# A change to a kernel

A Trainium2 kernel in raw Bass. Each change is traced through the code before it is run; then its result is given, and at the end why.

## The inputs

From the reference program:

~~~python
D_MODEL = 1024
BATCH = 1
SEQ = 1024
DEPTH = 1
MEM_LEN = 256
EPS = 1e-6
GM_GROUPS = 8
GM_GROUP_DIM = D_MODEL // GM_GROUPS
GM_WIDTH = GM_GROUPS * GM_GROUP_DIM
GM_CHUNK = 128
SSD_INNER = 2 * D_MODEL
SSD_HEAD_DIM = 64
SSD_HEADS = SSD_INNER // SSD_HEAD_DIM
SSD_GROUPS = 4
SSD_HPG = SSD_HEADS // SSD_GROUPS
SSD_STATE = 128
SSD_CONV = 4
SSD_CHUNK = 128
SSD_XBC = SSD_INNER + 2 * SSD_GROUPS * SSD_STATE
X_HEADS = 4
X_HEAD_DIM = D_MODEL // X_HEADS
FFN_DIM = 2816
FFN_CONV = 3
N_BRANCH = 2
IN_SIZES = (GM_WIDTH, GM_WIDTH, SSD_INNER, SSD_XBC, SSD_HEADS, D_MODEL, D_MODEL)
IN_COLS = sum(IN_SIZES)
kernel_name = "hybrid_gmlp_ssd_memxattn_convffn"
~~~

The reference program's inputs, by name, type and shape:

~~~text
x: float32 [1, 1024, 1024]
mem: float32 [1, 256, 1024]
norm_pre_mix: float32 [1, 1024]
norm_post_mix: float32 [1, 1024]
norm_pre_mem: float32 [1, 1024]
norm_mem_kv: float32 [1, 1024]
norm_post_mem: float32 [1, 1024]
norm_pre_ffn: float32 [1, 1024]
norm_post_ffn: float32 [1, 1024]
w_in: float32 [1, 1024, 9248]
gm_v_norm: float32 [1, 1024]
gm_w_s: float32 [1, 8, 128, 128]
gm_b_s: float32 [1, 8, 128]
ssd_conv_w: float32 [1, 4, 3072]
ssd_conv_b: float32 [1, 3072]
ssd_dt_bias: float32 [1, 32]
ssd_a_log: float32 [1, 32]
ssd_d: float32 [1, 32]
ssd_norm: float32 [1, 2048]
w_branch_a: float32 [1, 1024, 1024]
w_branch_b: float32 [1, 2048, 1024]
w_out: float32 [1, 1024, 1024]
xa_w_q: float32 [1, 1024, 1024]
xa_w_kv: float32 [1, 1024, 2048]
xa_w_o: float32 [1, 1024, 1024]
ffn_w_up: float32 [1, 1024, 5632]
ffn_conv_w: float32 [1, 3, 5632]
ffn_conv_b: float32 [1, 5632]
ffn_w_down: float32 [1, 2816, 1024]
~~~

## The kernel

This version passes the check below. Parts that the changes do not touch are left out, as marked.

~~~python
import concourse.bass as bass
from concourse import mybir
from contextlib import ExitStack
F32 = mybir.dt.float32
F32R = mybir.dt.float32r
ALU = mybir.AluOpType
ACT = mybir.ActivationFunctionType
AX = mybir.AxisListType
P = 128
SEQ = 1024
DM = 1024
KT = DM // P
NT = SEQ // P
HALF = 512
MEM = 256
# ... lines 16 to 19 left out
XG = HPG * HD // P
# ... lines 21 to 25 left out
FFN_TILES = 22
FFN_CONV = 3
FFN_STEPS = FFN_TILES // 2
XH = 4
XHD = 256
SSD_TILES = 16
# ... lines 32 to 45 stand in the diff
NORM_TILES = [8, 2, 8, 8]
NORM_T0 = [0, 8, 10, 18]
NORM_H0 = [0, 8, 9, 17]
NORM_G0 = [0, 16, 24, 40]
PRE_X, PRE_MEM_TOK, PRE_MEM, PRE_FFN = range(4)
def trunk(nc, a, out):
    ctx = ExitStack()
# ... lines 53 to 56 left out
    with ctx:
        def sb(name, shape, dt=F32, c=ctx):
            return c.enter_context(nc.sbuf_tensor(name, shape, dt))
        def sem(name):
            return ctx.enter_context(nc.semaphore(name))
        act_hi = sb("act_hi", [P, KT, SEQ], F32R)
        act_lo = sb("act_lo", [P, KT, SEQ], F32R)
        w_raw = sb("w_raw", [P, 2, 1024])
        w_hi = sb("w_hi", [P, 2, 1024], F32R)
        w_lo = sb("w_lo", [P, 2, 1024], F32R)
        ident = sb("ident", [P, P])
        tri = sb("tri", [P, P])
        after = sb("after", [P, P])
# ... lines 70 to 136 left out
        ssd.close()
        base.close()
        mixp = ExitStack()
        r2 = sb("r2", [P, NT, DM], c=mixp)
        r1 = sb("r1", [P, NT, DM], c=mixp)
        bs_bc = sb("bs_bc", [P, 8, P], c=mixp)
        junk2 = sb("junk2", [P, DM], c=mixp)
        y_in = sb("y_in", [P, 3, 4 * HALF], c=mixp)
        gate_in = sb("gate_in", [P, 3, SEQ], c=mixp)
        g_tmp = sb("g_tmp", [P, 2, HALF], c=mixp)
        mixp.close()
# ... lines 148 to 160 stand in the diff
        junk3 = sb("junk3", [P, DM], c=memp)
        bank_junk3 = sb("bank_junk3", [P, HALF], c=memp)
        memp.close()
        att = ExitStack()
        q_t = sb("q_t", [P, 2, SEQ], c=att)
        prob = sb("prob", [P, NT, MEM], c=att)
# ... lines 167 to 171 left out
        att.close()
        post2 = ExitStack()
        post_gain2 = sb("post_gain2", [P, DM], c=post2)
        junk4 = sb("junk4", [P, DM], c=post2)
# ... lines 176 to 190 left out
        bank = [ctx.enter_context(nc.psum_tensor(f"bank{i}", [P, HALF], F32)) for i in range(8)]
        w_in = [sem(f"w_in{i}") for i in range(2)]
        w_hi_done = sem("w_hi_done")
        w_split = sem("w_split")
        w_begun = sem("w_begun")
        sp_held = sem("sp_held")
        held = sem("held")
        masks = sem("masks")
        x_in = [sem(f"x_in{i}") for i in range(4)]
        rows_in, dt_cp, ws_in, dt_in = sem("rows_in"), sem("dt_cp"), sem("ws_in"), sem("dt_in")
        c_tr, c_ev = sem("c_tr"), sem("c_ev")
        n_sq, n_var, n_rt, n_xs = sem("n_sq"), sem("n_var"), sem("n_rt"), sem("n_xs")
        n_xa = sem("n_xa")
        n_tr, n_hi, n_lo = sem("n_tr"), sem("n_hi"), sem("n_lo")
        dt_w, dt_mm, dt_dve, dt_act, dt_cum, dt_exp = [sem(f"dt_{n}") for n in ("w", "mm", "dve", "act", "cum", "exp")]
        z_mm, z_ev, t_mm, t_ev, cv, sl, xt, xe = [sem(n) for n in ("z_mm", "z_ev", "t_mm", "t_ev", "cv", "sl", "xt", "xe")]
        g_mm, g_ev = sem("g_mm"), sem("g_ev")
        g_st = [sem(f"g_st{i}") for i in range(2)]
        y_st = sem("y_st")
        gc = sem("group_consts")
        xd_s, sk, rh, seg, ex, cb, sc, xdd_s = [sem(n) for n in ("xd_done", "skip_done", "rh", "seg", "ex", "cb", "sc", "xdd_done")]
        yd, yo, st, pv, yy, sq, ysv, ysr, ys, yt, ye = [sem(n) for n in ("yd", "yo", "st", "pv", "yy", "sq", "ysv", "ysr", "ys", "yt", "ye")]
        v_mm, v_ev, v_sq, v_var, v_rt, v_sc = [sem(n) for n in ("v_mm", "v_ev", "v_sq", "v_var", "v_rt", "v_sc")]
        gate_ld = [sem(f"gate_ld{i}") for i in range(3)]
        m_mm, m_ev, b_cp = [sem(n) for n in ("m_mm", "m_ev", "b_cp")]
        bs_in = sem("bs_in")
        b_mm, b_ev, b_hi, b_lo = [sem(n) for n in ("b_mm", "b_ev", "b_hi", "b_lo")]
        y_ld = [sem(f"y_ld{i}") for i in range(3)]
# ... lines 219 to 224 stand in the diff
        out_st = sem("out_st")
        o_xp = sem("o_xp")
        NORMS = (PRE_MEM, PRE_FFN)
        FIRST_ORDER = (0, 2, 1, 3)
        LEAD = 1
# ... lines 230 to 232 left out
        def yth(g, k):
            return g * NT + (k + Y_LEAD)
        LAST = GROUPS - 1
        GC = 9
        def y_half(h):
# ... lines 238 to 273 stand in the diff
                    if ready and t % 4 == 0:
# ... lines 275 to 281 stand in the diff
        SPLITS += [(p, kt, h * HALF, HALF) for p in (1, 2, 3) for h in range(2) for kt in range(KT)]
        def splits_done(p, h, kt):
            return kt + 1 if p == 0 else 8 + 16 * (p - 1) + 8 * h + kt + 1
        def split_source(k):
            p, kt, c0, n = SPLITS[k]
# ... lines 287 to 291 left out
            if p == 2:
                return r2[:, c0 // P:c0 // P + 4, kt * P:(kt + 1) * P]
# ... lines 294 to 300 left out
        def _(sp):
# ... lines 302 to 308 left out
            def load(i, slot, src, dst=None):
                if not (isinstance(i, int) and i < 2):
                    sp.wait_ge(w_split, i - 1)
                if not isinstance(i, int):
                    sp.sem_inc(sp_held, 1)
                sp.dma_start(w_raw[:, slot, :] if dst is None else dst, src).then_inc(w_in[slot], 16)
            def channel_tile(w, col):
                return w[:, bass.ds(col, P)].rearrange("(k p) c -> p k c", p=P)
            def token_tile(w, part, col):
                return w[2 * part * P:2 * (part + 1) * P, bass.ds(col, HALF)].rearrange("(k p) c -> p k c", p=P)
            def raw(slot, k):
                return w_raw[:, slot, :].rearrange("p (k c) -> p k c", k=k)
# ... lines 321 to 325 left out
            def ssd_loads(g, start=0):
                for j in range(start, SSD_TILES):
                    i = g * SSD_TILES + j
                    if j < 4:
                        load(i, j % 2, token_tile(win, j, Z_OFF + g * HALF), raw(j % 2, 2))
                    else:
                        load(i, j % 2, channel_tile(win, ssd_cols(g)[j - 4]), raw(j % 2, KT))
# ... lines 333 to 340 stand in the diff
                for j in range(8):
                    load(i0 + j, j % 2, channel_tile(w, j * P), raw(j % 2, KT))
# ... lines 343 to 353 stand in the diff
            def up_loads(i, step, pair):
                col = step * 2 * P + pair * P
                load(i, 0, channel_tile(up, col), raw(0, KT))
                load(i + 1, 1, channel_tile(up, col + FFN_TILES * P), raw(1, KT))
            def down_loads(i, step):
                rows_v = down[bass.ds(step * 2 * P, 2 * P), :].rearrange("(k p) c -> p k c", p=P)
                for n in range(2):
                    load(i + n, n, rows_v[:, :, n * HALF:(n + 1) * HALF], raw(n, 2))
# ... lines 362 to 381 left out
        def _(pool):
# ... lines 383 to 394 left out
            def split(i, slot, loads):
                pool.wait_ge(w_begun, i + LEAD)
                pool.wait_ge(w_in[slot], loads * 16)
                if not isinstance(i, int):
                    pool.sem_inc(held, 1)
                nc.gpsimd.tensor_scalar(w_hi[:, slot, :], w_raw[:, slot, :], 1.0, 1.0, ALU.mult, ALU.mult).then_inc(w_hi_done, 1)
                pool.wait_ge(w_hi_done, i + 1)
                nc.gpsimd.tensor_tensor(w_lo[:, slot, :], w_raw[:, slot, :], w_hi[:, slot, :].bitcast(F32),
                                        ALU.subtract).then_inc(w_split, 1)
# ... lines 404 to 436 left out
            for t in range(POOL_ADDS):
                pool.wait_ge(o_y, 1 + t + 1)
                nc.gpsimd.tensor_tensor(r1[:, t, :], r1[:, t, :], r2[:, t, :], ALU.add).then_inc(o_xp, 1)
        @block.tensor
        def _(pe):
            pe.sem_inc(yd, LEAD)
            pe.sem_inc(w_begun, LEAD)
# ... lines 444 to 448 left out
            def norm_transposes(u, src, free=None, halves=None):
                tiles = NORM_TILES[u]
                per = min(4, tiles)
                for h in range(tiles // per) if halves is None else halves:
                    if u < PRE_MEM:
                        pe.wait_ge(n_xs, NORM_T0[u] + per * (h + 1))
                    else:
                        pe.wait_ge(n_xs, NORM_T0[PRE_MEM] + 4 * (u - PRE_MEM) + 2 * (h + 1))
                        pe.wait_ge(n_xa, 4 * (u - PRE_MEM) + 2 * (h + 1))
                    for kt in range(KT):
                        q = h * KT + kt
                        if q >= 8 or q >= 4 and u == PRE_MEM_TOK:
                            pe.wait_ge(n_lo, NORM_G0[u] + q - 3)
                        elif free:
                            free(q)
                        for i in range(per):
                            m = nc.tensor.transpose(bank[norm_bank(u, q)][:, i * P:(i + 1) * P],
                                                    src[:, h * per + i, kt * P:(kt + 1) * P], ident[:, :])
                        m.then_inc(n_tr, 1)
            for h in range(2):
                norm_transposes(PRE_X, x_tok, lambda q: pe.wait_ge(c_ev, 4), [h])
# ... lines 470 to 512 left out
            def gate_half(g, q):
                j = 10 + q // 2
                if q % 2 == 0:
                    pe.wait_ge(w_split, g * SSD_TILES + (j + 1))
# ... lines 517 to 520 left out
                channels_half(j % 2, q % 2, q % 2, q % 2 == 0).then_inc(g_mm, 1)
            def to_tokens(g, idx):
                pe.wait_ge(sl, nth(g, 6, idx + 1))
                for h in range(2):
                    q = 2 * idx + h
                    pe.wait_ge(xe, nth(g, 10, max(0, q - 3)))
                    for i in range(4):
                        c = 4 * h + i
                        src = b_t if idx == XG else conv
                        m = nc.tensor.transpose(bank[4 + q % 4][:, i * P:(i + 1) * P], src[:, c * P:(c + 1) * P], ident[:, :])
                    m.then_inc(xt, 1)
            def ssd_group(g):
                def z_free(t):
                    pe.wait_ge(ye, yth(g, t + 1) - NT)
                for part in range(4):
                    pe.wait_ge(w_split, g * SSD_TILES + (part + 1))
                    tokens_tile(part % 2, part, z_mm, free=z_free)
                for idx in range(6):
                    pe.wait_ge(w_split, g * SSD_TILES + (4 + idx + 1))
                    for h in range(2):
# ... lines 541 to 545 left out
                        channels_half(idx % 2, h, b, h == 0).then_inc(t_mm, 1)
# ... lines 547 to 581 left out
            for n in range(2):
# ... lines 583 to 587 left out
                for part in range(4):
                    pe.wait_ge(w_split, W_V + 4 * n + part + 1)
                    tokens_tile(part % 2, part, v_mm, free=v_free)
            def mix(g):
                for h in range(2):
                    q = 2 * g + h
                    if q >= 4:
                        pe.wait_ge(m_ev, 2 * (q - 4) + 1)
# ... lines 596 to 600 left out
            def branch_tile(part, j, i):
                pe.wait_ge(w_split, W_BRANCH + i + 1)
                for h in range(2):
                    r = 16 * part + 2 * j + h
                    if r < 4:
                        pe.wait_ge(v_ev, 8 + r + 1)
                    elif r < 20:
                        pe.wait_ge(b_cp, r - 3)
                    else:
                        pe.wait_ge(b_ev, 2 * (r - 4 - 16) + 1)
                    def ready(kt, part=part, h=h):
                        if j == 0 and (part or h == 0):
                            pe.wait_ge(b_lo, splits_done(part, h, kt))
                    channels_half(i % 2, h, r % 4, h == 0, before=ready).then_inc(b_mm, 1)
                    if part == 0 and r >= 8:
                        if r == 8:
                            pe.wait_ge(v_sc, 8)
                        mix(r - 8)
# ... lines 619 to 636 stand in the diff
                    def free(t, n=n):
                        if n:
                            pe.wait_ge(o_ev, 16 * u + t + 1)
                            pe.wait_ge(o_sq, 16 * u + t + 1)
                        else:
                            free0(t)
                    def ready(kt, h, n=n):
                        if n == 0 and u == 0:
                            pe.wait_ge(b_lo, splits_done(3, h, kt))
                        elif n == 0 and h == 0:
                            pe.wait_ge(s_lo, kt + 1)
                    for part in range(4 - 2 * n):
                        pe.wait_ge(w_split, i0 + 4 * n + part + 1)
                        tokens_tile(part % 2, part, o_mm, free=free, ready=ready)
                pe.wait_ge(w_split, i0 + 7)
                for t in range(NT + OUT_LAG):
                    if t < NT:
                        m = tokens_block(0, 2, t, t, begins=t == 0)
                        if t == NT - 1:
                            m.then_inc(w_begun, 1)
                    if t == OUT_LAG:
                        pe.wait_ge(w_split, i0 + 8)
                    if t >= OUT_LAG:
                        tokens_block(1, 3, t - OUT_LAG, t - OUT_LAG).then_inc(o_mm, 1)
            def mix_banks(t):
# ... lines 662 to 691 stand in the diff
                    b = 4 + t // 2
                    if h and t % 2 == 0:
                        pe.wait_ge(p_ev, 4 * (h - 1) + t // 2 + 1)
                    for d in range(2):
                        m = nc.tensor.matmul(bank[b][:, (t % 2) * MEM:(t % 2 + 1) * MEM], q_t[:, d, t * P:(t + 1) * P],
                                             k_t[:, 2 * h + d, :], start=d == 0, stop=d == 1)
                    if t % 2:
                        m.then_inc(s_mm, 1)
                if h + 1 < XH:
                    queries(h + 1)
# ... lines 702 to 709 left out
                for q in range(4):
                    d, half = q // 2, q % 2
# ... lines 712 to 715 left out
            out_product(1, W_O, lambda t: pe.wait_ge(p_ev, 16) if t >= 4 else pe.wait_ge(q_ev, 16))
            norm_transposes(PRE_FFN, r2, banks_read(1), [0])
            def first_products():
                for half in range(2):
                    if half:
                        norm_transposes(PRE_FFN, r2, halves=[1])
                    for w in range(2):
                        pe.wait_ge(w_split, W_FFN + (w + 1))
                        def ready(kt, half=half, w=w):
                            if w == 0:
                                pe.wait_ge(n_lo, NORM_G0[PRE_FFN] + 8 * half + kt + 1)
                        channels_half(w, half, 2 * w + half, half == w, before=ready).then_inc(f_mm, 1)
            def up_products(i, u):
                for w in range(2):
                    pe.wait_ge(w_split, i + (w + 1))
                    for half in range(2):
                        b = 2 * w + half
                        if isinstance(u, int) and u == 1:
                            pe.wait_ge(f_ev, FIRST_ORDER.index(b) + 1)
                        else:
                            pe.wait_ge(f_ev, u * 4 + (b - 3))
                        channels_half(w, half, b, half == 0).then_inc(f_mm, 1)
            def down_block(step, r, n, t, f0, begins=False):
                pe.wait_ge(d_ad, step * 16 + (r + 1))
                for k in range(2):
                    fh, fl = (x[:, f0 + k, t * P:(t + 1) * P] for x in (f_hi, f_lo))
                    wh, wl = (w[:, n, k * HALF:(k + 1) * HALF] for w in (w_hi, w_lo))
                    for j, (x, w) in enumerate(((fh, wh), (fh, wl), (fl, wh))):
                        m = nc.tensor.matmul(bank[4 + r % 4][:, :], x, w, start=k == 0 and j == 0,
                                             stop=k == 1 and j == 2)
                        if begins and k == 0 and j == 0:
                            m.then_inc(w_begun, 1)
                m.then_inc(d_mm, 1)
            def down_products(i, step):
                pe.wait_ge(f_l, step * 2 + 2)
                for n in range(2):
                    pe.wait_ge(w_split, i + (n + 1))
# ... lines 753 to 766 left out
            for r, (n, t) in enumerate(LAST_ORDER):
                if t == 0:
                    pe.wait_ge(w_split, W_LAST + 7 + n)
                down_block(last, r, n, t, 2, r == 0)
        @block.scalar
        def _(act):
            A = nc.scalar.activation
# ... lines 774 to 777 left out
            def row_load(dst, src):
                act.dma_start(dst, src).then_inc(rows_in, 16)
# ... lines 780 to 787 left out
            def square(u, t, src, jk):
                if NORM_T0[u] + t:
                    act.wait_ge(n_sq, NORM_T0[u] + t)
                A(jk[:, :], src[:, t, :], ACT.Square, accum_out=stat[:, t:t + 1]).then_inc(n_sq, 1)
            def root(u, t, n=1):
                act.wait_ge(n_var, 2 * (NORM_H0[u] + t) + 2)
                A(stat_s[:, t:t + n], stat_r[:, t:t + n], ACT.Sqrt).then_inc(n_rt, 1)
            def norm_high(u, gain0, q, hi=act_hi):
                per = min(4, NORM_TILES[u]) * P
                h, kt = q // KT, q % KT
                act.wait_ge(n_tr, NORM_G0[u] + q + 1)
                A(hi[:, kt, h * per:(h + 1) * per], bank[norm_bank(u, q)][:, 0:per], ACT.Copy,
                  scale=consts[:, 3, gain0 + kt:gain0 + kt + 1]).then_inc(n_hi, 1)
# ... lines 801 to 822 left out
            def ssd_group(g):
# ... lines 824 to 831 left out
                for idx in range(6):
                    for h in range(2):
# ... lines 834 to 838 left out
                        A(xbc_raw[:, idx % 2, CONV - 1 + h * HALF:CONV - 1 + (h + 1) * HALF],
                          bank[2 * (idx % 2) + h][:, :], ACT.Copy).then_inc(t_ev, 1)
# ... lines 841 to 847 left out
                def y_square(c):
                    act.wait_ge(yy, nth(g, 32, 4 * c + 4))
                    act.wait_ge(sq, nth(g, 8, c))
                    A(sq_junk[:, :], xs[:, c, :], ACT.Square, accum_out=stat[:, c:c + 1]).then_inc(sq, 1)
                for c in range(NT):
                    for h in range(2):
                        act.wait_ge(seg, g * 16 + (2 * c + h + 1))
                        act.wait_ge(yd, nth(g, 8, c))
                        A(scores[:, h, :], bank[4 + h][:, :], ACT.Exp).then_inc(ex, 1)
# ... lines 857 to 861 left out
                A(stat_s[:, :], stat_r[:, :], ACT.Sqrt).then_inc(ysr, 1)
# ... lines 863 to 868 left out
            act.wait_ge(n_lo, NORM_G0[1])
# ... lines 870 to 875 left out
            def gate_load(k):
                if k >= 11:
                    act.wait_ge(b_ev, 4 * (k - 11) + 4)
                elif k >= 3:
                    act.wait_ge(m_ev, 4 * (k - 3) + 4)
                act.dma_start(gate_in[:, k % 3, :], gates_dram[(16, 8, 0)[k // 8] + k % 8]).then_inc(gate_ld[k % 3], 16)
            def y_load(m):
                if m >= 3:
                    act.wait_ge(b_lo, 2 * (m - 3) + 2 if m < 7 else 12)
                if m < 4:
                    src = ssd_dram[2 * m:2 * m + 2].rearrange("j p t -> p j t")
                else:
                    h, k = (m - 4) // 2, 8 + 4 * (m % 2)
                    src = ssd_dram[k:k + 4, :, h * HALF:(h + 1) * HALF].rearrange("j p t -> p j t")
                act.dma_start(y_in[:, m % 3, :].rearrange("p (j t) -> p j t", j=2 if m < 4 else 4), src).then_inc(y_ld[m % 3], 16)
            def high(k):
# ... lines 892 to 895 left out
                if p == 0:
                    act.wait_ge(w_begun, W_V + 4 + kt // 2 + 2 + LEAD)
                else:
                    act.wait_ge(b_mm, 16 * p - 1 + c0 // HALF)
                if p == 2:
                    act.wait_ge(m_ev, 32)
                if p == 3:
                    act.wait_ge(b_ev, 32 + 2 * (2 * kt + c0 // HALF) + 2)
                A(split_part(k, act_hi), split_source(k), ACT.Copy).then_inc(b_hi, 1)
# ... lines 905 to 908 left out
            def v_evac(n):
                for t in range(NT):
                    act.wait_ge(v_mm, 8 * n + t + 1)
                    A(r2[:, t, n * HALF:(n + 1) * HALF], bank[t][:, :], ACT.Gelu_apprx_tanh).then_inc(v_ev, 1)
# ... lines 913 to 920 left out
            for t in range(NT):
# ... lines 922 to 924 left out
                A(junk2[:, :], r2[:, t, :], ACT.Square, accum_out=stat[:, t:t + 1]).then_inc(v_sq, 1)
            act.wait_ge(v_var, 2)
            A(stat_s[:, :], stat_r[:, :], ACT.Sqrt).then_inc(v_rt, 1)
            y_load(5)
            y_load(6)
            def branch_evac(r):
                act.wait_ge(b_mm, r + 1)
                A(r1[:, r // 2, (r % 2) * HALF:(r % 2 + 1) * HALF], bank[r % 4][:, :], ACT.Copy).then_inc(b_cp, 1)
# ... lines 933 to 943 left out
            for k in range(10, 18):
                gate_load(k)
            for k in range(24, 32):
                high(k)
            gate_load(18)
# ... lines 949 to 955 stand in the diff
                square(PRE_MEM_TOK, t, mem_tok, junk2)
            root(PRE_MEM_TOK, 0, 2)
# ... lines 958 to 969 stand in the diff
                act.wait_ge(p_ev, 16)
                for kt in range(KT):
                    A(act_hi[:, kt, :], src[:, kt, :], ACT.Copy).then_inc(s_hi, 1)
            def bank_square(u, n, t, jk):
                act.wait_ge(o_mm, 16 * u + 8 * n + t + 1)
# ... lines 975 to 978 left out
                A(jk, bank[t][:, :], ACT.Square, accum_out=(stat_n, stat)[n][:, t:t + 1]).then_inc(o_sq, 1)
# ... lines 980 to 984 left out
            def pre_square(u, t, jk):
                act.wait_ge(o_x, 8 * u + t + 1)
                square(NORMS[u], t, r1, jk)
            def post_root(u, t):
                act.wait_ge(o_var, 17 * u + 2 * t + 3)
                A(stat_s[:, t:t + 1], stat_r[:, t:t + 1], ACT.Sqrt).then_inc(o_rt, 1)
            def pre_scale(u, t):
                act.wait_ge(n_rt, NORM_H0[NORMS[u]] + t + 1)
                A(r2[:, t, :], r1[:, t, :], ACT.Copy, scale=stat_s[:, t:t + 1]).then_inc(n_xa, 1)
            def post_norm(u, jk, bank_jk):
                for t in range(NT):
                    bank_square(u, 1, t, bank_jk)
                    if t >= 3:
                        root(NORMS[u], t - 3)
                    if t >= 2:
                        pre_square(u, t - 2, jk)
                    post_root(u, t)
                    if t >= 3 and t % 2:
                        pre_scale(u, t - 3)
            def first_highs(u, gain0, jk):
                for q in range(8):
                    if q == 0:
                        root(NORMS[u], NT - 3)
                    if q == 4:
                        pre_scale(u, NT - 2)
                    if 1 <= q < 3:
                        pre_square(u, NT - 3 + q, jk)
# ... lines 1012 to 1028 stand in the diff
            for h in range(XH):
                for t in range(NT):
                    act.wait_ge(a_mx, 5 * h + 5)
                    if h:
                        act.wait_ge(a_tr, 4 * h)
                    A(prob[:, t, :], bank[4 + t // 2][:, (t % 2) * MEM:(t % 2 + 1) * MEM], ACT.Exp,
# ... lines 1035 to 1037 left out
                for q in range(4):
                    act.wait_ge(p_mm, 4 * h + q + 1)
                    A(r2[:, 2 * h + q // 2, (q % 2) * HALF:(q % 2 + 1) * HALF], bank[4 + q][:, :], ACT.Copy).then_inc(p_ev, 1)
            split_highs(r2)
# ... lines 1042 to 1047 left out
            def raw_evac(u, b, first=False):
                if not first:
                    act.wait_ge(f_cv, u * 7 + (-4 if b < 2 else -1))
                A(up_raw[:, b // 2, FFN_CONV - 1 + (b % 2) * HALF:FFN_CONV - 1 + (b % 2 + 1) * HALF],
                  bank[b][:, :], ACT.Copy).then_inc(f_ev, 1)
            def gated(u, step, p):
                act.wait_ge(f_cv, u * 7 + 3)
                A(up_a[:, :], up_a[:, :], ACT.Gelu_apprx_tanh).then_inc(f_gl, 1)
# ... lines 1056 to 1058 left out
                A(f_hi[:, p, :], up_a[:, :], ACT.Copy).then_inc(f_h, 1)
# ... lines 1060 to 1066 left out
            act.wait_ge(n_lo, NORM_G0[PRE_FFN] + 16)
# ... lines 1068 to 1079 left out
            for t in range(NT):
                act.wait_ge(d_ad, 4 + 16 * last + LAST_ORDER.index((1, t)) + 1)
                act.wait_ge(o_sq, 32 + t)
                A(junk5[:, :], r2[:, t, :], ACT.Square, accum_out=stat[:, t:t + 1]).then_inc(o_sq, 1)
                act.wait_ge(o_var, 34 + 2 * t + 2)
                A(stat_s[:, t:t + 1], stat_r[:, t:t + 1], ACT.Sqrt).then_inc(o_rt, 1)
        @block.vector
        def _(dve):
# ... lines 1088 to 1094 left out
            def variance(u, t, n=1, between=None):
                dve.wait_ge(n_sq, NORM_T0[u] + t + n)
                s = slice(t, t + n)
                V.tensor_scalar(stat_v[:, s], stat[:, s], 1.0 / DM, EPS, ALU.mult, ALU.add).then_inc(n_var, 1)
                if between:
                    between()
                dve.wait_ge(n_var, 2 * (NORM_H0[u] + t) + 1)
                V.reciprocal(stat_r[:, s], stat_v[:, s]).then_inc(n_var, 1)
            def scale(u, t, src, dst):
                dve.wait_ge(n_rt, NORM_H0[u] + (0 if u == PRE_MEM_TOK else t) + 1)
                V.tensor_scalar(dst[:, t, :], src[:, t, :], stat_s[:, t:t + 1], None, ALU.mult).then_inc(n_xs, 1)
            def norm_low(u, gain0, q, hi=act_hi, lo=act_lo):
# ... lines 1107 to 1109 left out
                dve.wait_ge(n_hi, NORM_G0[u] + q + 1)
                V.scalar_tensor_tensor(out=lo[:, kt, s], in0=bank[norm_bank(u, q)][:, 0:per],
                                       scalar=consts[:, 3, gain0 + kt:gain0 + kt + 1], in1=hi[:, kt, s].bitcast(F32),
                                       op0=ALU.mult, op1=ALU.subtract).then_inc(n_lo, 1)
# ... lines 1114 to 1124 left out
            V.tensor_tensor(dtw_lo[:, :, :], dtw[:, :, :], dtw_hi[:, :, :].bitcast(F32), ALU.subtract).then_inc(dt_w, 1)
# ... lines 1126 to 1172 left out
            def ssd_group(g):
# ... lines 1174 to 1200 left out
                def token_evac(idx):
                    for h in range(2):
                        q = 2 * idx + h
                        dve.wait_ge(xt, g * 10 + (q + 1))
                        src = bank[4 + q % 4][:, :].rearrange("p (c d) -> p c d", d=P)
                        dst = b_tok[:, 4 * h:4 * h + 4, :] if idx == XG else xs[:, 4 * h:4 * h + 4, idx * P:(idx + 1) * P]
                        V.tensor_copy(dst, src).then_inc(xe, 1)
# ... lines 1208 to 1269 left out
            def low(k):
                dve.wait_ge(b_hi, k + 1)
                V.tensor_tensor(split_part(k, act_lo), split_source(k), split_part(k, act_hi).bitcast(F32),
                                ALU.subtract).then_inc(b_lo, 1)
# ... lines 1274 to 1276 left out
            V.tensor_scalar(stat_v[:, :], stat[:, :], 1.0 / DM, EPS, ALU.mult, ALU.add).then_inc(v_var, 1)
# ... lines 1278 to 1280 left out
            for t in range(NT):
                V.tensor_scalar(r2[:, t, :], r2[:, t, :], stat_s[:, t:t + 1], None, ALU.mult).then_inc(v_sc, 1)
            dve.wait_ge(bs_in, 16)
            def mix(g):
                for h in range(2):
# ... lines 1286 to 1288 left out
                    V.scalar_tensor_tensor(out=out_q, in0=bank[4 + q % 4][:, :].rearrange("p (c t) -> p c t", t=P),
                                           scalar=consts[:, 3, 32 + g:33 + g],
                                           in1=bs_bc[:, g, :].unsqueeze(1).to_broadcast([P, 4, P]),
                                           op0=ALU.mult, op1=ALU.add).then_inc(m_ev, 1)
                    dve.wait_ge(gate_ld[g % 3], 16 * (g // 3 + 1))
                    dve.wait_ge(m_ev, 2 * q + 1)
                    V.tensor_tensor(out_q, out_q, gate_in[:, g % 3, h * HALF:(h + 1) * HALF].rearrange("p (c t) -> p c t", t=P),
                                    ALU.mult).then_inc(m_ev, 1)
            for g in range(6):
                mix(g)
            for k in range(8, 16):
                low(k)
            mix(6)
# ... lines 1302 to 1307 stand in the diff
                s = slice(h * HALF, (h + 1) * HALF)
                gate = gate_in[:, k % 3, s]
                dve.wait_ge(b_mm, 16 + q + 1)
                dve.wait_ge(gate_ld[k % 3], 16 * (k // 3 + 1))
                if q < 16:
# ... lines 1313 to 1320 left out
                    V.tensor_tensor(r1[:, j, s], r1[:, j, s], g_tmp[:, h, :], ALU.add).then_inc(b_ev, 1)
                if q == 17:
                    variance(PRE_MEM_TOK, 0, 2)
                    for t in range(2):
                        scale(PRE_MEM_TOK, t, mem_tok, mem_tok)
# ... lines 1326 to 1331 stand in the diff
                        low(i)
            def out_evac(u, n, t, gain):
                dve.wait_ge(o_sq, 16 * u + 8 * n + t + 1)
                s = slice(n * HALF, (n + 1) * HALF)
                V.tensor_tensor(r2[:, t, s], bank[t][:, :], gain[:, s], ALU.mult).then_inc(o_ev, 1)
            def first_stats(u):
                dve.wait_ge(o_sq, 16 * u + 8)
                V.tensor_scalar(stat_w[:, :], stat_n[:, :], 1.0 / DM, EPS, ALU.mult, ALU.add).then_inc(o_var, 1)
            def post_var(u, t, between):
                dve.wait_ge(o_sq, 16 * u + 8 + t + 1)
                dve.wait_ge(o_var, 17 * u + 2 * t + 1)
                V.scalar_tensor_tensor(out=stat_v[:, t:t + 1], in0=stat[:, t:t + 1], scalar=1.0 / DM,
# ... lines 1344 to 1352 left out
            def post_norm(u, gain):
                first_stats(u)
                for t in range(NT):
                    post_var(u, t, lambda: out_evac(u, 1, t, gain))
                    if t >= 2:
                        variance(NORMS[u], t - 2, between=lambda: residual(u, t - 1))
                    elif t:
                        residual(u, t - 1)
                    if t >= 3 and t % 2 == 0:
                        scale(NORMS[u], t - 3, r1, r2)
            dve.wait_ge(gain_in, 16)
            for t in range(NT):
                out_evac(0, 0, t, post_gain)
            dve.wait_ge(xr_in, 16)
            post_norm(0, post_gain)
            def norm_lows(u, gain0):
                residual(u, NT - 1)
                scale(NORMS[u], NT - 3, r1, r2)
                for q in range(16):
                    if q == 4:
                        scale(NORMS[u], NT - 1, r1, r2)
                    if q < 2:
                        variance(NORMS[u], NT - 2 + q)
                    norm_low(NORMS[u], gain0, q)
            norm_lows(0, 8)
            for h in range(XH):
                for b in range(4):
                    dve.wait_ge(s_mm, 4 * h + b + 1)
                    V.tensor_reduce(out=a_max[:, 2 * b:2 * b + 2], in_=bank[4 + b][:, :].rearrange("p (t m) -> p t m", m=MEM),
                                    axis=AX.X, op=ALU.max).then_inc(a_mx, 1)
# ... lines 1383 to 1392 left out
            for kt in range(KT):
                dve.wait_ge(s_hi, kt + 1)
                V.tensor_tensor(act_lo[:, kt, :], r2[:, kt, :], act_hi[:, kt, :].bitcast(F32), ALU.subtract).then_inc(s_lo, 1)
# ... lines 1396 to 1401 left out
            V.memset(r2[:, :, :], 0.0).then_inc(o_y, 1)
# ... lines 1403 to 1423 left out
            def low_pair(u, p):
                dve.wait_ge(f_h, u + 1)
                V.tensor_tensor(f_lo[:, p, :], up_a[:, :], f_hi[:, p, :].bitcast(F32), ALU.subtract).then_inc(f_l, 1)
# ... lines 1427 to 1458 left out
            def last_norm(t):
# ... lines 1460 to 1462 left out
                if t >= POOL_ADDS:
                    dve.wait_ge(o_y, 1 + t + 1)
                    V.tensor_tensor(r1[:, t, :], r1[:, t, :], r2[:, t, :], ALU.add).then_inc(o_x, 1)
            def last_var(t):
                dve.wait_ge(o_sq, 32 + t + 1)
                V.tensor_scalar(stat_v[:, t:t + 1], stat[:, t:t + 1], 1.0 / DM, EPS, ALU.mult, ALU.add).then_inc(o_var, 1)
# ... lines 1469 to 1503 left out
~~~

## The check

Each version is built for the chip and then run in the instruction-level simulator with its race detector on. The run must end, and the outputs must be finite and agree with the reference within bounds. A version can fail by a data race, a semaphore race, a deadlock, NaN or inf, wrong values, a read of memory that it has not written, or a refusal by the build. The simulator fills memory that was never written with NaN and refuses most reads of bytes that still belong to an earlier tile. The race detector takes semaphore waits and drains, with what follows from them, as order. Queue order serves between TensorE's matmuls and transposes, except in the row-tile case below; on another engine it does not order a compute instruction's write after an earlier compute instruction's read, whatever the distance. It also counts as data races, when nothing orders them, two engines on one PSUM bank and 32-partition quadrant, reads included; two matmuls from different row tiles of one tiling mode into one bank and quadrant; and two Pool instructions in which different Q7 cores both read or both write the same 16 partitions, the cores being counted from each operand's start partition. A wait on an engine's compute instruction covers its earlier compute instructions. Most reads of SBUF or PSUM bytes last written under another tensor's name are refused, padding included.

## Change 1, to the kernel above

~~~diff
--- before.py
+++ after.py
@@ -32,14 +32,14 @@
 W_SSD = 0
 W_V = W_SSD + GROUPS * SSD_TILES
 W_BRANCH = W_V + 8
-W_OUT = W_BRANCH + 32
+W_OUT = W_BRANCH + 24
 W_VM = W_OUT + 8
-W_Q = W_VM + 8
+W_Q = W_VM + 4
 W_O = W_Q + 8
 W_FFN = W_O + 8
 FFN_W = 6
-BRANCH_A = ["a0", "a1", "a2", "k0", "k1", "a3", "k2", "k3", "a4", "k4", "a5", "k5", "a6", "k6", "k7", "a7"]
-BRANCH_A = [(name[0] == "k", int(name[1])) for name in BRANCH_A]
+KV_TILES = 12
+KV_AFTER = {2: range(0, 3), 3: range(3, 6), 4: range(6, 8), 5: range(8, 10), 6: range(10, 12)}
 W_LAST = W_FFN - 2 + (FFN_STEPS - 1) * FFN_W
 LAST_ORDER = [(n, t - 3 * n) for t in range(NT + 3) for n in range(2) if 0 <= t - 3 * n < NT]
 POOL_ADDS = 6
@@ -148,13 +148,18 @@
         keep.close()
         later = ExitStack()
         pad = sb("ws_t_place", [P, 8, P], c=later)
+        kvw = ExitStack()
+        mem_tok = sb("mem_tok", [P, 2, DM], c=kvw)
+        kv_raw = sb("kv_raw", [P, 2, 1024], c=kvw)
+        kv_hi = sb("kv_hi", [P, 2, 1024], F32R, kvw)
+        kv_lo = sb("kv_lo", [P, 2, 1024], F32R, kvw)
+        kvw.close()
         r2_ = sb("r2_place", [P, NT, DM], c=later)
         r1_ = sb("r1_place", [P, NT, DM], c=later)
         kv = ExitStack()
         v_tok = sb("v_tok", [P, 2, DM], c=kv)
         k_t = sb("k_t", [P, 8, MEM], c=kv)
         memp = ExitStack()
-        mem_tok = r2_[:, 0:2, :]
         mem_hi = sb("mem_hi", [P, KT, MEM], F32R, memp)
         mem_lo = sb("mem_lo", [P, KT, MEM], F32R, memp)
         post_gain = sb("post_gain", [P, DM], c=memp)
@@ -219,6 +224,8 @@
         s_hi, s_lo = sem("s_hi"), sem("s_lo")
         o_mm, o_ev, o_sq, o_var, o_rt, o_y, o_x = [sem(n) for n in ("o_mm", "o_ev", "o_sq", "o_var", "o_rt", "o_y", "o_x")]
         gain_in, xr_in, mem_in = sem("gain_in"), sem("xr_in"), sem("mem_in")
+        kv_in = [sem(f"kv_in{i}") for i in range(2)]
+        kv_begun, kv_h, kv_l = sem("kv_begun"), sem("kv_h"), sem("kv_l")
         k_mm, k_ev = sem("k_mm"), sem("k_ev")
         q_mm, q_ev, s_mm, a_mx, a_ex, a_pn, a_tr, a_te, p_mm, p_ev = [sem(n) for n in ("q_mm", "q_ev", "s_mm", "a_mx", "a_ex", "a_pn", "a_tr", "a_te", "p_mm", "p_ev")]
         f_mm, f_ev, f_cv, f_gl, f_h, f_l, d_mm, d_ad = [sem(n) for n in ("f_mm", "f_ev", "f_cv", "f_gl", "f_h", "f_l", "d_mm", "d_ad")]
@@ -238,36 +245,36 @@
             return zs[:, 4 * h:4 * h + 4, :].rearrange("p a b -> p (a b)").rearrange("p (j c t) -> p j c t", j=XG, c=4)
         def bc(ap, shape):
             return ap.unsqueeze(2).to_broadcast(shape)
-        def wcols(slot, k):
-            return w_hi[:, slot, k * P:(k + 1) * P], w_lo[:, slot, k * P:(k + 1) * P]
+        RING = (w_hi, w_lo, w_begun)
+        KV_RING = (kv_hi, kv_lo, kv_begun)
         def norm_bank(u, q):
             if u != PRE_MEM_TOK and q < 8:
                 return q
             return 4 + q % 4
-        def channels_half(slot, half, bk, first_inc, hi=act_hi, lo=act_lo, n=HALF, before=None):
+        def channels_half(slot, half, bk, first_inc, hi=act_hi, lo=act_lo, n=HALF, before=None, ring=RING):
             for kt in range(KT):
                 if before:
                     before(kt)
-                wh, wl = wcols(slot, kt)
+                wh, wl = (w[:, slot, kt * P:(kt + 1) * P] for w in ring[:2])
                 ah, al = (t[:, kt, half * n:(half + 1) * n] for t in (hi, lo))
                 for i, (w, x) in enumerate(((wh, ah), (wh, al), (wl, ah))):
                     m = nc.tensor.matmul(bank[bk][:, 0:n], w, x, start=kt == 0 and i == 0,
                                          stop=kt == KT - 1 and i == 2)
                     if first_inc and kt == 0 and i == 0:
-                        m.then_inc(w_begun, 1)
+                        m.then_inc(ring[2], 1)
             return m
-        def tokens_block(slot, part, t, bk, hi=act_hi, lo=act_lo, begins=False, kk_only=None):
+        def tokens_block(slot, part, t, bk, hi=act_hi, lo=act_lo, begins=False, kk_only=None, ring=RING):
             for kk in range(2) if kk_only is None else [kk_only]:
                 kt = 2 * part + kk
-                wh, wl = (w[:, slot, kk * HALF:(kk + 1) * HALF] for w in (w_hi, w_lo))
+                wh, wl = (w[:, slot, kk * HALF:(kk + 1) * HALF] for w in ring[:2])
                 ah, al = (x[:, kt, t * P:(t + 1) * P] for x in (hi, lo))
                 for i, (x, w) in enumerate(((ah, wh), (ah, wl), (al, wh))):
                     m = nc.tensor.matmul(bank[bk][:, :], x, w, start=kt == 0 and i == 0,
                                          stop=kt == KT - 1 and i == 2)
                     if begins and kk == 0 and i == 0:
-                        m.then_inc(w_begun, 1)
+                        m.then_inc(ring[2], 1)
             return m
-        def tokens_tile(slot, part, done, tiles=NT, hi=act_hi, lo=act_lo, free=None, bk0=0, ready=None):
+        def tokens_tile(slot, part, done, tiles=NT, hi=act_hi, lo=act_lo, free=None, bk0=0, ready=None, ring=RING):
             for kk in range(2):
                 kt = 2 * part + kk
                 for t in range(tiles):
@@ -275,7 +282,7 @@
                         ready(kt, t // 4)
                     if kt == 0 and free:
                         free(t)
-                    m = tokens_block(slot, part, t, bk0 + t, hi, lo, begins=t == 0, kk_only=kk)
+                    m = tokens_block(slot, part, t, bk0 + t, hi, lo, begins=t == 0, kk_only=kk, ring=ring)
                     if kt == KT - 1:
                         m.then_inc(done, 1)
         SPLITS = [(0, kt, 0, SEQ) for kt in range(KT)]
@@ -333,8 +340,8 @@
             ssd_loads(0)
             with sp.Fori(1, GROUPS) as g:
                 ssd_loads(g)
-            def token_loads(i0, w, col0=0):
-                for n in range(2):
+            def token_loads(i0, w, col0=0, halves=2):
+                for n in range(halves):
                     for part in range(4):
                         load(i0 + 4 * n + part, part % 2, token_tile(w, part, col0 + n * HALF), raw(part % 2, 2))
             def channel_loads(i0, w):
@@ -343,11 +350,9 @@
             token_loads(W_V, win, V_OFF)
             channel_loads(W_BRANCH, a["w_branch_b"][0, 0:DM, :])
             channel_loads(W_BRANCH + 8, a["w_branch_b"][0, DM:2 * DM, :])
-            for i, (key, j) in enumerate(BRANCH_A):
-                w = a["xa_w_kv"][0, :, 0:DM] if key else a["w_branch_a"][0]
-                load(W_BRANCH + 16 + i, i % 2, channel_tile(w, j * P), raw(i % 2, KT))
+            channel_loads(W_BRANCH + 16, a["w_branch_a"][0])
             token_loads(W_OUT, a["w_out"][0])
-            token_loads(W_VM, a["xa_w_kv"][0], DM)
+            token_loads(W_VM, a["xa_w_kv"][0], DM + HALF, 1)
             channel_loads(W_Q, a["xa_w_q"][0])
             token_loads(W_O, a["xa_w_o"][0])
             up, down = a["ffn_w_up"][0], a["ffn_w_down"][0]
@@ -619,18 +624,23 @@
             for part in range(2):
                 for j in range(8):
                     branch_tile(part, j, 8 * part + j)
-            for i, (key, j) in enumerate(BRANCH_A):
-                if key:
-                    pe.wait_ge(w_split, W_BRANCH + 16 + i + 1)
-                    if j < 4:
-                        pe.wait_ge(n_lo, NORM_G0[PRE_MEM])
-                    else:
-                        pe.wait_ge(k_ev, j - 3)
-                    channels_half(i % 2, 0, 4 + j % 4, True, mem_hi, mem_lo, MEM).then_inc(k_mm, 1)
+            def kv_product(m):
+                pe.wait_ge(kv_l, m + 1)
+                if m < 4:
+                    pe.wait_ge(n_lo, NORM_G0[PRE_MEM])
+                elif m <= 8:
+                    pe.wait_ge(k_ev, m - 3)
+                if m < 8:
+                    channels_half(m % 2, 0, 4 + m % 4, True, mem_hi, mem_lo, MEM, ring=KV_RING).then_inc(k_mm, 1)
                 else:
-                    branch_tile(2, j, 16 + i)
-                    if j == 1:
-                        norm_transposes(PRE_MEM_TOK, mem_tok, lambda q: pe.wait_ge(m_ev, 32))
+                    tokens_tile(m % 2, m - 8, k_mm, 2, mem_hi, mem_lo, bk0=4, ring=KV_RING,
+                                free=lambda t: pe.wait_ge(k_ev, 4 + t + 1))
+            for j in range(8):
+                branch_tile(2, j, 16 + j)
+                if j == 1:
+                    norm_transposes(PRE_MEM_TOK, mem_tok, lambda q: pe.wait_ge(m_ev, 32))
+                for m in KV_AFTER.get(j, ()):
+                    kv_product(m)
             OUT_LAG = 3
             def out_product(u, i0, free0):
                 for n in range(2):
@@ -662,30 +672,42 @@
                 if t < 4:
                     pe.wait_ge(b_ev, 32 + 2 * (12 + t) + 1)
                 else:
-                    pe.wait_ge(k_ev, t + 1)
+                    pe.wait_ge(k_ev, 10)
             out_product(0, W_OUT, mix_banks)
             def banks_read(u):
                 def free(q):
                     pe.wait_ge(o_ev, 16 * u + 8 + q + 1)
                     pe.wait_ge(o_sq, 16 * u + 8 + q + 1)
                 return free
-            for n in range(2):
-                norm_transposes(PRE_MEM, r2, banks_read(0), [n])
-                for part in range(4):
-                    pe.wait_ge(w_split, W_VM + 4 * n + part + 1)
-                    tokens_tile(part % 2, part, k_mm, 2, mem_hi, mem_lo,
-                                free=lambda t, n=n: pe.wait_ge(n_lo, NORM_G0[PRE_MEM] + 2 * n + t + 1), bk0=2 * n)
+            for part in range(4):
+                pe.wait_ge(w_split, W_VM + part + 1)
+                tokens_tile(part % 2, part, k_mm, 2, mem_hi, mem_lo, free=banks_read(0))
+            def values_read(q):
+                if q < 2:
+                    pe.wait_ge(k_ev, 10 + q + 1)
+                else:
+                    banks_read(0)(q)
+            norm_transposes(PRE_MEM, r2, values_read, [0])
+            def first_queries():
+                for half in range(2):
+                    if half:
+                        norm_transposes(PRE_MEM, r2, halves=[1])
+                    for d in range(2):
+                        pe.wait_ge(w_split, W_Q + d + 1)
+                        def ready(kt, half=half, d=d):
+                            if d == 0:
+                                pe.wait_ge(n_lo, NORM_G0[PRE_MEM] + 8 * half + kt + 1)
+                        channels_half(d, half, 2 * d + half, half == d, before=ready).then_inc(q_mm, 1)
             def queries(h):
                 for d in range(2):
                     pe.wait_ge(w_split, W_Q + 2 * h + d + 1)
                     for half in range(2):
-                        r = 4 * h + 2 * d + half
-                        if h:
-                            pe.wait_ge(q_ev, r - 3)
-                        channels_half(d, half, 2 * d + half, half == 0).then_inc(q_mm, 1)
+                        b = 2 * d + half
+                        pe.wait_ge(q_ev, FIRST_ORDER.index(b) + 1 if h == 1 else 4 * h + b - 3)
+                        channels_half(d, half, b, half == 0).then_inc(q_mm, 1)
+            first_queries()
             pe.wait_ge(n_lo, NORM_G0[PRE_FFN])
             pe.wait_ge(k_ev, 12)
-            queries(0)
             for h in range(XH):
                 pe.wait_ge(q_ev, 4 * h + 4)
                 for t in range(NT):
@@ -949,7 +971,7 @@
             for k in range(32, 40):
                 high(k)
             act.wait_ge(b_lo, 40)
-            act.dma_start(mem_tok, a["mem"][0].rearrange("(t p) d -> p t d", p=P)).then_inc(mem_in, 16)
+            act.dma_start(mem_tok[:, :, :], a["mem"][0].rearrange("(t p) d -> p t d", p=P)).then_inc(mem_in, 16)
             gate_load(19)
             act.wait_ge(mem_in, 16)
             for t in range(2):
@@ -958,12 +980,39 @@
             gate_load(20)
             for q in range(8):
                 norm_high(PRE_MEM_TOK, 24, q, mem_hi)
-            for key, j in BRANCH_A:
-                if key:
-                    act.wait_ge(k_mm, j + 1)
-                    A(k_t[:, j, :], bank[4 + j % 4][:, 0:MEM], ACT.Copy).then_inc(k_ev, 1)
-                elif 2 <= j <= 4:
+            def kv_load(m):
+                if m >= 2:
+                    act.wait_ge(kv_l, m - 1)
+                w = a["xa_w_kv"][0]
+                if m < 8:
+                    src = w[:, m * P:(m + 1) * P]
+                else:
+                    src = w[2 * (m - 8) * P:2 * (m - 7) * P, DM:DM + HALF]
+                act.dma_start(kv_raw[:, m % 2, :].rearrange("p (k c) -> p k c", k=KT if m < 8 else 2),
+                              src.rearrange("(k p) c -> p k c", p=P)).then_inc(kv_in[m % 2], 16)
+            def kv_high(m):
+                act.wait_ge(kv_in[m % 2], 16 * (m // 2 + 1))
+                if m >= 2:
+                    act.wait_ge(kv_begun, m)
+                A(kv_hi[:, m % 2, :], kv_raw[:, m % 2, :], ACT.Copy).then_inc(kv_h, 1)
+                if m + 2 < KV_TILES:
+                    kv_load(m + 2)
+            kv_load(0)
+            kv_load(1)
+            kv_high(0)
+            kv_high(1)
+            for j in range(2, 7):
+                if j <= 4:
                     gate_load(19 + j)
+                for m in KV_AFTER[j]:
+                    if 2 <= m + 1 < KV_TILES:
+                        kv_high(m + 1)
+                    if m < 8:
+                        act.wait_ge(k_mm, m + 1)
+                        A(k_t[:, m, :], bank[4 + m % 4][:, 0:MEM], ACT.Copy).then_inc(k_ev, 1)
+            for t in range(2):
+                act.wait_ge(k_mm, 8 + t + 1)
+                A(v_tok[:, t, 0:HALF], bank[4 + t][:, :], ACT.Copy).then_inc(k_ev, 1)
             for k in range(40, 56):
                 high(k)
             def split_highs(src):
@@ -1012,17 +1061,22 @@
                         root(NORMS[u], NT - 3 + q)
                     norm_high(NORMS[u], gain0, q)
             post_norm(0, junk3, bank_junk3[:, :])
-            first_highs(0, 8, junk3)
-            for n in range(2):
-                if n:
-                    for q in range(8, 16):
-                        norm_high(PRE_MEM, 8, q)
-                for t in range(2):
-                    act.wait_ge(k_mm, 8 + 2 * n + t + 1)
-                    A(v_tok[:, t, n * HALF:(n + 1) * HALF], bank[2 * n + t][:, :], ACT.Copy).then_inc(k_ev, 1)
+            def last_scales(u, jk):
+                root(NORMS[u], NT - 3)
+                for t in (NT - 2, NT - 1):
+                    pre_square(u, t, jk)
+                    root(NORMS[u], t)
+                pre_scale(u, NT - 2)
+            last_scales(0, junk3)
+            for t in range(2):
+                act.wait_ge(k_mm, 10 + t + 1)
+                A(v_tok[:, t, HALF:DM], bank[t][:, :], ACT.Copy).then_inc(k_ev, 1)
+            for q in range(16):
+                norm_high(PRE_MEM, 8, q)
             def query_evac(h):
-                for r in range(4):
-                    act.wait_ge(q_mm, 4 * h + r + 1)
+                for i in range(4):
+                    r = FIRST_ORDER[i] if h == 0 else i
+                    act.wait_ge(q_mm, 4 * h + i + 1)
                     A(q_t[:, r // 2, (r % 2) * HALF:(r % 2 + 1) * HALF], bank[r][:, :], ACT.Copy).then_inc(q_ev, 1)
             act.wait_ge(n_lo, NORM_G0[PRE_FFN])
             query_evac(0)
@@ -1302,6 +1356,10 @@
             for k in range(16, 24):
                 low(k)
             mix(7)
+            def kv_low(m):
+                dve.wait_ge(kv_h, m + 1)
+                V.tensor_tensor(kv_lo[:, m % 2, :], kv_raw[:, m % 2, :], kv_hi[:, m % 2, :].bitcast(F32),
+                                ALU.subtract).then_inc(kv_l, 1)
             for q in range(32):
                 j, h = q // 2 % 8, q % 2
                 k = 8 + q // 2
@@ -1326,6 +1384,12 @@
                 if q == 19:
                     for k in range(8):
                         norm_low(PRE_MEM_TOK, 24, k, mem_hi, mem_lo)
+                    kv_low(0)
+                    kv_low(1)
+                if q % 2 and (q - 16) // 2 in KV_AFTER:
+                    for m in KV_AFTER[(q - 16) // 2]:
+                        if 2 <= m + 1 < KV_TILES:
+                            kv_low(m + 1)
                 if q in (14, 15, 30, 31):
                     first = 24 + 16 * (q // 16) + 8 * h
                     for i in range(first, first + 8):
~~~

### Trace

1. The diff, hunk by hunk.
   - Constants: `W_OUT` is `W_BRANCH + 24`, `W_Q` is `W_VM + 4`, and `KV_AFTER` spreads 12 kv tiles over j = 2..6.
   - Tensors: `mem_tok`, `kv_raw`, `kv_hi`, `kv_lo` go in a closed stack ahead of `r2_place`.
   - Semaphores: `kv_in` (2), `kv_begun`, `kv_h`, `kv_l`.
   - Matmul helpers take `ring`.
   - SP loads: the k tiles leave the ring, and `W_VM` has one half.
   - PE: `kv_product`, value product in banks 0 and 1, `first_queries`, new `q_ev` waits.
   - ACT: `kv_load`, `kv_high`, early `v_tok` evacuation; later `last_scales`, evacuation, 16 `norm_high` calls; reordered `query_evac`.
   - DVE: `kv_low` inside the q loop. `norm_lows` is in no hunk.

2. Ring indices. `W_V` is 64 if GROUPS is 4, `W_BRANCH` 72, `W_OUT` 96, `W_VM` 104, `W_Q` 108, `W_O` 116, `W_FFN` 124. Every base stays even, so slot `i % 2` on the load side matches the product side. The Pool's own tile loop is among the lines left out, so its count rests on the constants.

3. Space and names. Each of the four new tensors is 2 × 1024 × 4 = 8 KiB, 32 KiB together, the size of `r2_place`. Do they clobber live `r2`? ACT runs `act.wait_ge(b_lo, 40)` before the `mem_tok` DMA, and every `kv_load` comes later on ACT. `b_lo` 40 closes the splits that read `r2`, and `high` for p == 2 had waited for `m_ev` 32. The next writer under the name `r2` is `out_evac(0, 0, t, ...)`, which waits for `o_sq`. That follows `o_mm`, which PE signals after `kv_product(11)`, itself behind `kv_l` 12. So the kv reads are ordered before the write.

4. Early `v_tok` write. By the printed allocation order `v_tok` lies over `bs_bc` and `junk2`. ACT writes it after `k_mm` 9. The chain behind that, `kv_product` waiting for `n_lo` 24, passes through DVE after `mix(7)` and after the squares into `junk2`. No race appears here.

5. The kv ring. `kv_load(2)` waits for `kv_l` 1, so low 0 (and high 0 through `kv_h`) is done with slot 0. `kv_high(2)` waits for `kv_begun` 2: product 1 has begun, so product 0 has finished. A middle trip: `kv_high(7)` waits for `kv_begun` 7, so product 5 is over. The last: `kv_high(11)` waits for 11. Each `kv_in` slot has one DMA in flight, since the next load follows the wait for the previous one.

6. Could the interleave stall? At j = 2 PE runs products 0 and 1 on lows 0 and 1, which DVE made at q = 19. Product 1 begins, `kv_high(2)` runs, and DVE runs `kv_low(2)` after q = 21. ACT's `gate_load(21)` waits for `b_ev` 44, which is 32 + 2 × 6, reached by q = 21 ahead of that `kv_low`. At j = 3, `gate_load(22)` waits for 48, reached at q = 23. Product 2 has its low by then. At j = 6, m = 11 asks for no further high. The cycle is open everywhere.

7. PSUM for keys and values. Product m = 4 reuses bank 4 after `k_ev` 1. The tokens use banks 4 and 5 with `k_ev` 5 and 6, the evacuations of m = 4 and 5. `mix_banks` waits for `k_ev` 10, covering banks 4 to 7. The second value half goes to banks 0 and 1 after `banks_read(0)`, and transposes q = 0 and 1 wait for `k_ev` 11 and 12.

8. `first_queries`. The order of banks is 0, 2, 1, 3, matching `FIRST_ORDER`. Tile 1's `w_begun` comes with half == d == 1, after tile 0's last use. For h = 1 the waits on banks 0, 1, 2, 3 are `q_ev` 1, 3, 2, 4; for h = 2, b = 0 the wait is 5. These counts fit.

9. The moved statistics. The new ACT order after `post_norm(0, ...)` is `last_scales`: `root(5)`, `pre_square(6)`, `root(6)`, `pre_square(7)`, `root(7)`, `pre_scale(6)`; then the two evacuations; then `norm_high(PRE_MEM, 8, q)` from q = 0. The removed `first_highs(0, 8, junk3)` interleaved these with the highs: `if 1 <= q < 3: pre_square(u, NT - 3 + q, jk)` put square 7 at q = 2, after `norm_high` of q = 0 and 1. Does DVE still meet this order?

10. DVE runs the unchanged `norm_lows(0, 8)`: `residual(0, 7)`, `scale(..., 5, ...)`, then at q = 0 `variance(NORMS[u], NT - 2 + q)`, meaning tile 6, followed directly by `norm_low(..., 0)`. Only at q = 1 comes `variance` of tile 7.

11. Numbers for `n_var`. `NORM_H0[PRE_MEM]` is 9. `post_norm` on DVE reaches variance of tile 5 (t = 7, t - 2), so `n_var` is 2 × 14 + 2 = 30. Variance 6 at q = 0 takes it to 32. ACT's `root(7)` runs `act.wait_ge(n_var, 2 * (NORM_H0[u] + t) + 2)`, which is 2 × 16 + 2 = 34.

12. Numbers for `n_hi`. `NORM_G0[PRE_MEM]` is 24, and the `PRE_X` and `PRE_MEM_TOK` highs give 16 + 8 = 24. `norm_low(q = 0)` runs `dve.wait_ge(n_hi, NORM_G0[u] + q + 1)`, value 25. The 25th increment is `norm_high(PRE_MEM, 8, 0)`, which ACT issues only after `root(7)`.

13. The cycle. ACT stands at `root(7)` until `n_var` 34; DVE supplies 33 and 34 only from variance 7, behind its own wait for `n_hi` 25; ACT supplies 25 only after `root(7)`. Can another engine raise either? The printed increments of `n_var` are in `variance` on DVE and those of `n_hi` in `norm_high` on ACT. The Trainium skill's architecture page says each engine has its own instruction stream and program counter, synchronised through semaphores, so neither engine skips past its wait. PE also stops: `values_read(0)` wants `k_ev` 11, behind `root(7)` on ACT.

14. Could the order of `square` rescue it? `pre_square(7)` needs `o_x` 8, which `residual(0, 7)` gives before the loop, and it needs `n_sq` 17, from square 6. ACT passes both, leaving `n_sq` at 18 with nobody on DVE at variance 7 yet. The stall is the same on every schedule.

15. Weighing. The kv ring is the riskiest new memory traffic, and its `kv_l`, `kv_begun` and `kv_h` waits order every reuse that the printed lines show. The certain fault is the ACT and DVE cycle between `last_scales` and `norm_lows`, met after the first output product. No earlier race was found, so the forecast is that the run stops there with ACT, DVE and PE waiting for ever.

Verdict before the run: it deadlocks (chance of passing: 3 in 100).

### Result

The version deadlocked.

~~~text
DeadlockException: Deadlock detected!
simulate(): machine quiescent with 45 timeline(s) still parked — deadlock:
  core 0 I-343: parked on SemWait { wait: SyncWait { sync_type: semaphore, id: 103, ant_name: Some("w_split"), wait_mode: sem_ge_imm, wait_value: Some(110), wait_reg: None }, receive_overhead_ns: 0 }
  core 0 I-4795: parked on SemWait { wait: SyncWait { sync_type: semaphore, id: 203, ant_name: Some("k_ev"), wait_mode: sem_ge_imm, wait_value: Some(11), wait_reg: None }, receive_overhead_ns: 29 }
  core 0 I-739: parked on SemWait { wait: SyncWait { sync_type: semaphore, id: 104, ant_name: Some("w_begun"), wait_mode: sem_ge_reg, wait_value: None, wait_reg: Some("Pool_tmp_735") }, receive_overhead_ns: 8 }
  core 0 I-8112: parked on SemWait { wait: SyncWait { sync_type: semaphore, id: 119, ant_name: Some("n_var"), wait_mode: sem_ge_imm, wait_value: Some(34), wait_reg: None }, receive_overhead_ns: 8 }
[cut]
~~~

## Trying a fix

Steps 10 to 13 found this fault. The message agrees: I-8112 waits for `n_var` 34, ACT's `root(7)`, and I-4795 for `k_ev` 11, PE's `values_read(0)`. The list is cut before any wait for `n_hi` 25. For u = 0 the repair has to put variance 7 ahead of `norm_low` 0.

~~~diff
--- before.py
+++ after.py
@@ -1433,8 +1433,11 @@
                 residual(u, NT - 1)
                 scale(NORMS[u], NT - 3, r1, r2)
+                if u == 0:
+                    for t in (NT - 2, NT - 1):
+                        variance(NORMS[u], t)
                 for q in range(16):
                     if q == 4:
                         scale(NORMS[u], NT - 1, r1, r2)
-                    if q < 2:
+                    if u and q < 2:
                         variance(NORMS[u], NT - 2 + q)
                     norm_low(NORMS[u], gain0, q)
~~~

Squares 6 and 7 need `o_x` 7 and 8, both given before the new loop, so `n_var` reaches 34 without any high. ACT then evacuates the values, `k_ev` reaches 12, and PE transposes. Scale 7 at q = 4 precedes the second half, which wants `n_xs` 14. For u = 1 the order stays as it was. The remaining risk is a fault in the query products or attention that the stall hid; the printed bank counts fit, so a pass is likely. Chance of passing: 87 in 100.

The patched version passed the check.

The pass confirms that nothing behind the stall fails in the simulator; the patched version was not run on a chip. The patch cures the fault: for u = 0 both variances precede the first low, and u = 1 keeps its order. It takes back no part of the change; only `norm_low` 0 now stands behind variance 7 on DVE. That `o_x` reaches 7 and 8 before the new loop rests on the body of `residual`, which is left out. The repair did not have to move variance 7: putting ACT's two value evacuations and then `norm_high` 0 ahead of `root(7)` would be another place, not run here. The first of the evacuations would have to move too, since transpose 0 waits for `k_ev` 11 and `norm_high` 0 for that transpose.

## Why change 1 failed

A wait can pass only if its producer does not itself stand behind that wait. The rule comes from the code's wait counts; by the Trainium skill's hang guide an unsatisfiable set of semaphore waits hangs, so a chip would hang too. Before the change `first_highs(0, 8, junk3)` protected these lines: highs 0 and 1 came before `root(7)`, and so freed DVE to reach variance 7.

The trace in hindsight. The forecast was right, with the right cause. Steps 9 to 13 decided it, by setting the moved statistics against the unchanged DVE loop, and they hold. Step 2 took GROUPS as 4, and the parked `w_split` 110 fits `W_Q` 108. Step 4's overlap of `v_tok` with `bs_bc` and `junk2` rested on allocations partly left out. The orders closed in steps 3 to 8 are supported in the simulator by the patched version's pass; on a chip they are not run.

To carry over. When one engine's sequence of waits and increments is regrouped, walk the unchanged code of the engines that it waits for beside it, and check that each wait's producer does not itself stand behind that wait or a later step of the regrouped sequence.
